# A change to a kernel

A Trainium2 kernel in raw Bass. Each change is traced through the code before it is run; then its result is given, and at the end why.

## The inputs

From the reference program:

~~~python
D_MODEL = 2048
BATCH = 1
SEQ = 128
DEPTH = 1
DEC_BATCH = 1
DEC_SEQ = 512
PAST_LEN = 128
GRID_W = 64
A_HEADS = 16
A_KV_HEADS = 4
A_GROUP = A_HEADS // A_KV_HEADS
A_HEAD_DIM = 64
A_WIDTH = A_HEADS * A_HEAD_DIM
A_KV_WIDTH = A_KV_HEADS * A_HEAD_DIM
WINDOW = 128
BLOCK = 128
ROPE_BASE = 10000.0
M_HEADS = 4
M_HEAD_DIM = 256
M_WIDTH = M_HEADS * M_HEAD_DIM
M_CHUNK = 64
EPS = 1e-6
NEG_INF = -1e30
SPLITS = (A_WIDTH, A_KV_WIDTH, A_KV_WIDTH, A_WIDTH,
          M_WIDTH, M_WIDTH, M_WIDTH, M_WIDTH, M_WIDTH, 4 * M_HEADS,
          D_MODEL, D_MODEL)
IN_WIDTH = sum(SPLITS)
kernel_name = 'hybrid_mlstm_swa_diffusion_step'
_drawn_inputs = setup_inputs
def setup_inputs(seed: int = 0) -> dict:
    key = jax.random.key(seed)
    ks = jax.random.split(key, 20)
    f32 = jnp.float32
    def nrm(k, shape, scale=1.0):
        return jax.random.normal(k, shape, f32) * scale
    H = M_HEADS
    forget_bias = jnp.linspace(3.0, 6.0, H, dtype=f32)
    zeros_h = jnp.zeros((H,), f32)
    b_gates = nrm(ks[13], (DEPTH, 4 * H), 0.01) + jnp.concatenate([zeros_h, forget_bias, zeros_h, forget_bias])[None, :]
    return {
        'x_prompt': nrm(ks[0], (BATCH, SEQ, D_MODEL)),
        'x_sample': nrm(ks[1], (DEC_BATCH, DEC_SEQ, D_MODEL)),
        'cache_k': nrm(ks[2], (DEC_BATCH, DEPTH, PAST_LEN, A_KV_HEADS, A_HEAD_DIM)),
        'cache_v': nrm(ks[3], (DEC_BATCH, DEPTH, PAST_LEN, A_KV_HEADS, A_HEAD_DIM)),
        'state_C': nrm(ks[4], (DEC_BATCH, DEPTH, 2, M_HEADS, M_HEAD_DIM, M_HEAD_DIM), 0.1),
        'state_n': nrm(ks[5], (DEC_BATCH, DEPTH, 2, M_HEADS, M_HEAD_DIM), 0.1),
        'state_m': nrm(ks[6], (DEC_BATCH, DEPTH, 2, M_HEADS)),
        'c': nrm(ks[7], (DEC_BATCH, D_MODEL)),
        'c_ctx': nrm(ks[8], (D_MODEL,)),
        'w_ada': nrm(ks[9], (DEPTH, D_MODEL, 3 * D_MODEL), 0.5 * D_MODEL ** -0.5),
        'b_ada': nrm(ks[10], (DEPTH, 3 * D_MODEL), 0.02),
        'norm_pre_w': 1.0 + nrm(ks[11], (DEPTH, D_MODEL), 0.02),
        'norm_post_w': 1.0 + nrm(ks[12], (DEPTH, D_MODEL), 0.02),
        'w_in': nrm(ks[14], (DEPTH, D_MODEL, IN_WIDTH), D_MODEL ** -0.5),
        'b_gates': b_gates,
        'mlstm_norm_w': 1.0 + nrm(ks[15], (DEPTH, M_WIDTH), 0.02),
        'attn_sink': nrm(ks[16], (DEPTH, A_HEADS), 0.5),
        'w_proj_a': nrm(ks[17], (DEPTH, M_WIDTH, D_MODEL), M_WIDTH ** -0.5),
        'w_proj_b': nrm(ks[18], (DEPTH, A_WIDTH, D_MODEL), A_WIDTH ** -0.5),
        'w_out': nrm(ks[19], (DEPTH, D_MODEL, D_MODEL), D_MODEL ** -0.5),
    }
def setup_inputs(seed=0):
    import zlib
    import numpy as np
    out = dict(_drawn_inputs(seed))
    spreads = {}
    factors = {'state_n': 4.036,
     'state_m': 2.704,
     'norm_post_w': 24.817,
     'mlstm_norm_w': 24.791,
     'attn_sink': 33.924,
     'cache_k': 5.813,
     'cache_v': 4.86}
    for name, (base, spread) in spreads.items():
        noise = np.random.default_rng([zlib.crc32(name.encode()), seed]).standard_normal(out[name].shape)
        drawn = base * np.exp(spread * noise) if base else spread * noise
        out[name] = __import__('jax').numpy.asarray(drawn.astype(out[name].dtype))
    for name, factor in factors.items():
        out[name] = (out[name] * factor).astype(out[name].dtype)
    return out
~~~

## The kernel

This version passes the check below. Parts that the changes do not touch are left out, as marked.

~~~python
from contextlib import ExitStack
import numpy as np
import concourse.bass as bass
from concourse import mybir
F32 = mybir.dt.float32
F32R = mybir.dt.float32r
ALU = mybir.AluOpType
ACT = mybir.ActivationFunctionType
AX_X = mybir.AxisListType.X
P = 128
D = 2048
KT = D // P
LAT, CTX = 512, 128
TOK = LAT + CTX
HALF_TOK = TOK // 2
NB = LAT // P
A_HEADS, KV_HEADS, HD = 16, 4, 64
M_HEADS, MD = 4, 256
EPS = 1e-6
# ... lines 20 to 22 left out
COL_M = 2560
COL_SCAN = 7680
COL_MERGE = 7696
RB_K, RB_V, RB_Z = 8, 10, 12
# ... lines 27 to 42 stand in the diff
        t[:, C_BAND + 512 * i:C_BAND + 512 * i + P] = lo
        t[:, C_BAND + 512 * i + 256:C_BAND + 512 * i + 384] = hi
    pos = np.arange(LAT)
    freq = np.float32(10000.0) ** (-np.arange(16, dtype=np.float32) / np.float32(16))
    for d in range(P):
        at = (pos // 64 if d % 64 < 32 else pos % 64).astype(np.float32)
# ... lines 49 to 52 left out
class Chain:
    def __init__(self, eng, sem):
        self.eng, self.sem, self.n, self.i, self.per = eng, sem, 0, 0, 0
    def link(self, ins):
        ins.then_inc(self.sem, 1)
        self.n += 1
        self.eng.wait_ge(self.sem, self.n + self.per * self.i)
    def enter(self, i, per):
        self.start, self.i, self.per = self.n, i, per
# ... lines 62 to 65 left out
def hybrid_layer(nc, x_prompt, x_sample, cache_k, cache_v, state_C, state_n, state_m, c, c_ctx, w_ada, b_ada,
                 norm_pre_w, norm_post_w, w_in, b_gates, mlstm_norm_w, attn_sink, w_proj_a, w_proj_b, w_out,
                 constants, y_prompt, y_sample, new_k, new_v, new_C, new_n, new_m):
    proj = nc.dram_tensor("proj_dram", (RB_ALL * P, TOK), F32, kind="Internal").ap()
    rrow = nc.dram_tensor("rrow_dram", (2 * M_HEADS, TOK), F32, kind="Internal").ap()
    gsum = nc.dram_tensor("gsum_dram", (P, 2 * D), F32, kind="Internal").ap()
    w_in_v = w_in[0].rearrange("(k p) n -> p k n", p=P)
    w_ada_v = w_ada[0].rearrange("(k p) n -> p k n", p=P)
# ... lines 74 to 76 left out
    with ExitStack() as ctx:
        def sb(name, shape, dt=F32):
            return ctx.enter_context(nc.sbuf_tensor(name, shape, dt))
        def sem(name):
            return ctx.enter_context(nc.semaphore(name))
        bank = [ctx.enter_context(nc.psum_tensor(f"bank{i}", [P, 512], F32)) for i in range(8)]
        ab = bank[4:8]
        XH = sb("XH", [P, KT, TOK], F32R)
        XL = sb("XL", [P, KT, TOK], F32R)
        Y = sb("Y", [P, KT, TOK])
        RAW = sb("RAW", [P, 4, 1024])
# ... lines 88 to 98 stand in the diff
        COLS = sb("COLS", [P, 5, 100])
        COLH = sb("COLH", [P, 5, 4])
        M0B = sb("M0B", [P, 2, M_HEADS])
        M0H = sb("M0H", [P, 2])
        MNH = sb("MNH", [P, 2])
        ENM = sb("ENM", [P, 5, 2])
        DEN = sb("DEN", [P, 2])
        ZERO = sb("ZERO", [P, 8])
        HP = sb("HP", [P, 1])
# ... lines 108 to 113 stand in the diff
            cursor[0] += n
            assert cursor[0] <= 11500, cursor[0]
            v = WORK[:, at:at + n]
            return v.rearrange(shape, **kw) if shape else v
        GI, GF, GT, GB, GM = (work(TOK) for _ in range(5))
        BIAS = work(2)
# ... lines 120 to 129 stand in the diff
        band = [AC[:, C_BAND - C_PERM + 512 * i:C_BAND - C_PERM + 512 * (i + 1)] for i in range(3)]
        cos, sin = AC[:, C_COS - C_PERM:C_SIN - C_PERM], AC[:, C_SIN - C_PERM:C_END - C_PERM]
        QT = work(2 * TOK, "p (c t) -> p c t", c=2)
        ZT = work(2 * TOK, "p (c t) -> p c t", c=2)
# ... lines 134 to 180 left out
        SSQ = work(20, "p (b n) -> p b n", b=5)
        SQS = work(512)
        OR = Y[:, :, :].rearrange("p k t -> p (k t)").rearrange("p (b n) -> p b n", b=5)
        XT = OR
        rows_in, const_in, x_in, aconst_in = sem("rows_in"), sem("const_in"), sem("x_in"), sem("aconst_in")
# ... lines 186 to 198 stand in the diff
        scan_in, scan_t, scan_e, scan_ln, scan_rows, scan_stored = (
            sem(n) for n in ("scan_in", "scan_t", "scan_e", "scan_ln", "scan_rows", "scan_stored"))
        cols_psum, cols_done = sem("cols_psum"), sem("cols_done")
        pads_zero, att_in, prep_psum, roped, kv_out, kvo_ready, ez_done = (
            sem(n) for n in ("pads_zero", "att_in", "prep_psum", "roped", "kv_out", "kvo_ready", "ez_done"))
        s_psum, neg_max, probs, probs_t, probs_t_sb, o_psum, o_ready, ot_psum, yb_done = (
            sem(n) for n in ("s_psum", "neg_max", "probs", "probs_t", "probs_t_sb", "o_psum", "o_ready", "ot_psum",
                             "yb_done"))
        ones_col, ml_in, ml_gates_in, ml_vt, ml_vt_sb, ml_s, ml_pre, ml_decay, ml_p, ml_sp, ml_pp, ml_w, ml_qs, ml_kw = (
            sem(n) for n in ("ones_col", "ml_in", "ml_gates_in", "ml_vt", "ml_vt_sb", "ml_s", "ml_pre", "ml_decay", "ml_p",
# ... lines 209 to 214 left out
        sig_done, merged = sem("sig_done"), sem("merged")
        m_hi, m_lo, gw_psum, gw_done = sem("m_hi"), sem("m_lo"), sem("gw_psum"), sem("gw_done")
        o_copied, o_sq, o_ms, o_root, o_y, stored = (
            sem(n) for n in ("o_copied", "o_sq", "o_ms", "o_root", "o_y", "stored"))
        xr_in = [sem(f"xr_in{i}") for i in range(5)]
        act_chain, dve_chain, pool_chain = sem("act_chain"), sem("dve_chain"), sem("pool_chain")
        block = ctx.enter_context(nc.Block())
        @block.sync
        def _(sp):
            sp.dma_start(CK[:, :], constants[:, 0:C_PERM]).then_inc(const_in, 16)
# ... lines 225 to 242 stand in the diff
                sp.dma_start(RAW[:, slot, :].rearrange("p (k n) -> p k n", k=k), src).then_inc(raw_in[slot], 16)
            def in_tile(t, i, col):
                for x in range(2):
# ... lines 246 to 259 stand in the diff
                sp.dma_start(AR[:, q % 2, :].rearrange("p (k n) -> p k n", k=2),
# ... lines 261 to 273 stand in the diff
            sp.wait_ge(gada_used, 32)
# ... lines 275 to 280 stand in the diff
                sp.wait_ge(kv_out, 32 * g + 16)
                rows = proj[bass.ds(HD * g + RB_K * P, HD), :]
                for e in range(2):
                    sp.dma_start(KK[HD * e:HD * e + HD, P:P + LAT], rows[:, 0:LAT]).then_inc(att_in, 16)
                sp.dma_start(QT, proj[bass.ds(256 * g, 256), :].rearrange("(c p) t -> p c t", p=P)).then_inc(att_in, 16)
                for e in range(2):
                    sp.dma_start(KK[HD * e:HD * e + HD, 768:896], rows[:, LAT:TOK]).then_inc(att_in, 16)
                    sp.dma_start(CKG[:, HD * e:HD * e + HD], cache_k[0, 0, :, g, :]).then_inc(att_in, 16)
                sp.dma_start(VVT[0:HD, :], proj[bass.ds(HD * g + RB_V * P, HD), :]).then_inc(att_in, 16)
# ... lines 290 to 293 left out
            with sp.Fori(0, 4) as g:
                for k in range(L1_TILES):
                    col = COL_MERGE + P * k + 2 * P * g if k < 2 else COL_M + P * (k - 2) + 10 * P * g
# ... lines 297 to 344 left out
            for b in range(5):
                sp.wait_ge(o_y, b + 1)
                dst = y_sample[0, b * P:(b + 1) * P, :] if b < NB else y_prompt[0]
                sp.dma_start(dst, OR[:, b, :]).then_inc(stored, 16)
# ... lines 349 to 352 left out
        def _(pool):
            chain = Chain(pool, pool_chain)
            nc.gpsimd.memset(HP[:, :], -0.5).then_inc(mnull, 1)
# ... lines 356 to 374 stand in the diff
                at = 32 * (r // 8)
                pool.dma_start(BIAS[at:at + 4, col:col + 1],
                               b_gates[0, r:r + 4].rearrange("(p o) -> p o", o=1)).then_inc(scan_in, 16)
            for r in range(2):
                pool.dma_start(M0R[32 * r:32 * r + 4, :],
                               state_m[0, 0, r].rearrange("(p o) -> p o", o=1)).then_inc(scan_in, 16)
# ... lines 381 to 394 stand in the diff
                        end = TOK - 1 if r == 0 else LAT
                        pool.dma_start(rrow[4 * r:4 * r + 4, :], GF[at:at + 4, :]).then_inc(scan_stored, 16)
                        pool.dma_start(new_m[0, 0, r].rearrange("(p o) -> p o", o=1),
# ... lines 398 to 404 stand in the diff
            chain.link(nc.gpsimd.memset(KK[:, 0:P], 0.0))
            nc.gpsimd.memset(KK[:, P + LAT:2 * P + LAT], 0.0).then_inc(pads_zero, 1)
            with pool.Fori(0, KV_HEADS) as g:
# ... lines 408 to 443 left out
            for b in range(5):
                if b == 3:
                    pool.wait_ge(lo_done, 2 * T_END)
                src = x_sample[0, b * P:(b + 1) * P, :] if b < NB else x_prompt[0]
                pool.dma_start(XRB[b], src).then_inc(xr_in[b], 16)
            pool.wait_ge(o_ms, 1)
            nc.gpsimd.tensor_tensor(RSTD[:, :], SS[:, :], HP[:, 0:1].to_broadcast([P, 5]), ALU.pow).then_inc(o_root, 1)
        @block.scalar
# ... lines 452 to 464 stand in the diff
                                               bank[2 * (t % 2) + n][:, 0:HALF_TOK], ACT.Copy)
                ins.then_inc(out_ready, 1)
            chain = Chain(act, act_chain)
            def sigmoid(out, z):
                chain.link(nc.scalar.activation(out, z, ACT.Exp, scale=-1.0))
                chain.link(nc.scalar.activation(out, out, ACT.Ln, bias=1.0))
# ... lines 471 to 499 stand in the diff
                    nc.scalar.activation(GB[0:36, :], GB[0:36, :], ACT.Ln, bias=1.0).then_inc(scan_ln, 1)
            with act.Fori(0, 4) as ch:
                for k in range(4):
# ... lines 503 to 505 left out
            with act.Fori(0, KV_HEADS) as kv:
# ... lines 507 to 516 left out
                def copy_pt(u):
# ... lines 518 to 520 left out
                    lo, cols = (P, 512) if u < 2 else (0, 512) if u < 8 else (0, P)
# ... lines 522 to 538 left out
            with act.Fori(0, M_HEADS) as h:
                chain.enter(h, 4)
                def decays():
                    act.wait_ge(ml_pre, h + 1)
                    for r in range(2):
                        for i in range(NB):
                            lo = p_at(r, i, i)
# ... lines 546 to 589 left out
            def out_squares(n, nst):
                for b in range(5):
# ... lines 592 to 594 left out
                    nc.scalar.activation(SQS, bank[b][:, :], ACT.Square,
                                         accum_out=SSQ[:, b, bass.ds(n + nst, 1)]).then_inc(o_sq, 1)
# ... lines 597 to 609 left out
        def _(dve):
            chain = Chain(dve, dve_chain)
            V = nc.vector
            def lo(i, per, gs):
                dve.wait_ge(hi_done, per * i + (gs + 1))
                V.tensor_tensor(WL[:, gs % 2, :], RAW[:, gs % 4, :], WH[:, gs % 2, :].bitcast(F32),
                                ALU.subtract).then_inc(lo_done, 1)
            dve.wait_ge(silu_e, 1)
# ... lines 618 to 663 stand in the diff
                    chain.link(V.tensor_scalar(GI[R, :], GI[R, :], BIAS[R, 0:1], None, ALU.add))
                    chain.link(V.tensor_scalar(GT[R, :], GF[R, :], BIAS[R, 1:2], None, ALU.add))
                    V.scalar_tensor_tensor(GB[R, :], GT[R, :], -1.0, GT[R, :], ALU.mult, ALU.min).then_inc(scan_t, 1)
                    dve.wait_ge(scan_ln, 1)
                    chain.link(V.scalar_tensor_tensor(GT[R, :], GT[R, :], 0.0, GB[R, :], ALU.min, ALU.subtract))
                    for r in range(2):
                        at = slice(32 * r, 32 * r + 4)
                        for c0, c1 in ((0, LAT), (LAT, TOK)):
                            cs = slice(c0, c1) if r == 0 else slice(c1 - 1, c0 - 1 if c0 else None, -1)
                            first = M0R[at, :] if c0 == 0 else 0.0
                            V.tensor_tensor_scan(GB[at, cs], GT[at, cs], GT[at, cs], 0.0, ALU.add, ALU.bypass)
                            chain.link(V.tensor_tensor_scan(GM[at, cs], GT[at, cs], GI[at, cs], first, ALU.add, ALU.max))
                    for r in range(2):
                        at = slice(32 * r, 32 * r + 4)
                        V.tensor_tensor(TA[at, :], GI[at, :], GB[at, :], ALU.subtract)
# ... lines 679 to 692 stand in the diff
                            acc = GACC[:, v, bass.ds(512 * ch, 512)]
                            at = 2 * q + k + 16 * v
                            ins = V.scalar_tensor_tensor(acc, AR[:, q % 2, 512 * k:512 * k + 512], VC[:, at:at + 1],
                                                         acc, ALU.mult, ALU.add)
                        if k == 0:
# ... lines 698 to 703 stand in the diff
                chain.enter(kv, PER_KV)
                def prepare():
                    dve.wait_ge(prep_psum, kv + 1)
# ... lines 707 to 899 left out
            def merge(i, u):
# ... lines 901 to 903 left out
                for gi in range(2):
                    for n in range(2):
                        cs = slice(n * HALF_TOK, (n + 1) * HALF_TOK)
# ... lines 907 to 921 left out
            def out_copy(n, nst):
                dve.wait_ge(w_used, 8 * n + (2 * T_OUT + 8 * nst + 8))
                for b in range(5):
                    cs = bass.ds(512 * n + 512 * nst, 512)
                    V.tensor_tensor(OR[:, b, cs], bank[b][:, :], GW[:, b // NB, cs], ALU.mult).then_inc(o_copied, 1)
            def gate_rows(j):
                dve.wait_ge(gw_psum, j + 1)
                cs = slice(512 * (j % 4), 512 * (j % 4) + 512)
# ... lines 930 to 948 left out
            for b in range(5):
                dve.wait_ge(xr_in[b], 16)
                V.scalar_tensor_tensor(OR[:, b, :], OR[:, b, :], RSTD[:, b:b + 1], XRB[b],
                                       ALU.mult, ALU.add).then_inc(o_y, 1)
        @block.tensor
        def _(pe):
            def transpose(out, in_, k=P):
                return pe.transpose(out, in_, ident[0:k, 0:k])
            pe.wait_ge(const_in, 16)
            pe.wait_ge(rows_in, 16 * 5)
# ... lines 959 to 999 stand in the diff
                for k in range(8):
                    if k_wait is not None:
                        pe.wait_ge(k_wait, k0 + k + 1)
                    for wi, (w, x) in enumerate(((wh, XH), (wh, XL), (wl, XH))):
                        for n in range(2):
                            ins = pe.matmul(banks[n][:, 0:HALF_TOK], w[:, k, :],
                                            x[:, k0 + k, n * HALF_TOK:(n + 1) * HALF_TOK],
# ... lines 1007 to 1032 stand in the diff
                def prepare():
                    pe.wait_ge(att_in, 11 * 16 * kv + 11 * 16)
                    pe.wait_ge(yb_done, 10 * kv + 1)
# ... lines 1036 to 1041 left out
                def scores(u):
# ... lines 1043 to 1049 left out
                    for e in range(2):
                        at = slice(HD * e, HD * e + HD)
# ... lines 1052 to 1218 left out
def kernel(**inputs):
# ... lines 1220 to 1223 left out
    for name in _INS:
        a = np.ascontiguousarray(inputs[name])
        arrays[f"in_{name}_dram"] = a
        args.append(nc.dram_tensor(f"in_{name}_dram", a.shape, mybir.dt.from_np(a.dtype), kind="ExternalInput").ap())
    arrays["constants_dram"] = shape_constants()
    args.append(nc.dram_tensor("constants_dram", (P, C_END), F32, kind="ExternalInput").ap())
    for i, shape in enumerate(_OUTS):
        args.append(nc.dram_tensor(f"out_{i}_dram", shape, F32, kind="ExternalOutput").ap())
# ... lines 1232 to 1234 left out
~~~

## The check

Each version is built for the chip and then run in the instruction-level simulator with its race detector on. The run must end, and the outputs must be finite and agree with the reference within bounds. A version can fail by a data race, a semaphore race, a deadlock, NaN or inf, wrong values, a read of memory that it has not written, or a refusal by the build. The simulator fills memory that was never written with NaN and refuses most reads of bytes that still belong to an earlier tile.

## Change 1, to the kernel above

~~~diff
--- before.py
+++ after.py
@@ -27,16 +27,33 @@
 RB_MQ, RB_MK, RB_MV, RB_MO, RB_MZ = 20, 28, 36, 44, 52
 RB_SCAN, RB_GA, RB_GB = 60, 61, 77
 RB_ALL = 93
-T_L0, T_L1, T_L2, T_MERGE, T_OUT, T_END = 5, 21, 69, 93, 109, 125
+T_L0, T_L1, T_L2, T_MERGE, T_OUT, T_END = 2, 18, 66, 90, 106, 122
 L1_TILES, L2_TILES = 12, 6
-ADA_USES = 16
-C_IDENT, C_TRIF, C_TRIB, C_PERM, C_BAND, C_COS, C_SIN, C_END = 0, 128, 256, 384, 512, 2048, 2560, 3072
+START_RAW, START_W = 6, 4
+START = []
+for _j in range(8):
+    START += [("ada", _j, _q) for _q in range(8)]
+    if _j >= 2:
+        START.append(("tiles", _j - 2, 0))
+START += [("tiles", 6, 0), ("tiles", 7, 0)]
+N_START = len(START)
+def start_at(kind, j, q=0):
+    return START.index((kind, j, q))
+def start_w(g):
+    return g % START_W if g < N_START - 2 else g - (N_START - 2)
+def start_w_free(g):
+    return max((p for p in range(g) if start_w(p) == start_w(g)), default=-1) + 1
+def start_raw_count(g):
+    return sum(16 if START[p][0] == "ada" else 32 for p in range(g % START_RAW, g + 1, START_RAW))
+WIDE_FREE = max(p for p in range(N_START) if start_w(p) >= 2) + 1
+C_IDENT, C_TRIF, C_TRIB, C_SEL, C_PERM, C_BAND, C_COS, C_SIN, C_END = 0, 128, 256, 384, 392, 520, 2056, 2568, 3080
 def shape_constants():
     t = np.zeros((P, C_END), np.float32)
     row, col = np.arange(P)[:, None], np.arange(P)[None, :]
     t[:, C_IDENT:C_IDENT + P] = row == col
     t[:, C_TRIF:C_TRIF + P] = np.where(row <= col, 0.0, NEG)
     t[:, C_TRIB:C_TRIB + P] = np.where(row >= col, 0.0, NEG)
+    t[0:4, C_SEL:C_SEL + 2] = np.array([[1, 0], [0, 1], [1, 0], [0, 1]], np.float32)
     t[:, C_PERM:C_PERM + P] = np.where(col % 32 < 16, -1.0 * (row == col + 16), 1.0 * (row == col - 16))
     left, right, full = np.where(col >= row, 0.0, NEG), np.where(col <= row, 0.0, NEG), np.full((P, P), NEG)
     for i, (lo, hi) in enumerate(((full, right), (left, right), (left, full))):
@@ -88,11 +105,12 @@
         WH = sb("WH", [P, 2, 1024], F32R)
         WL = sb("WL", [P, 2, 1024], F32R)
         OUTS = sb("OUTS", [P, 2, TOK])
-        CK = sb("CK", [P, 384])
+        CK = sb("CK", [P, C_PERM])
         ROWS = sb("ROWS", [88, P])
         VC = sb("VC", [P, 88])
         MODS = sb("MODS", [P, 32, 2])
         SCL = sb("SCL", [P, KT, 2])
+        CS = sb("CS", [P, KT, 4], F32R)
         ONES = sb("ONES", [P, P])
         SS = sb("SS", [P, 5])
         RSTD = sb("RSTD", [P, 5])
@@ -108,6 +126,7 @@
         WORK = sb("WORK", [P, 11500])
         ident = CK[:, 0:P]
         tri = [CK[:, P:2 * P], CK[:, 2 * P:3 * P]]
+        sel = CK[0:4, C_SEL:C_SEL + 2]
         cursor = [0]
         def work(n, shape=None, **kw):
             at = cursor[0]
@@ -120,10 +139,17 @@
         M0R = work(1)
         TA = work(TOK)
         AR = work(2048, "p (s n) -> p s n", s=2)
-        SQ = AR.rearrange("p s n -> p (s n)")
-        MR = work(1024, "p (u n) -> p u n", u=2)
+        MR = work(512)
+        SCN = work(TOK)
         cursor[0] = 11500 - 2 * D
         GACC = work(2 * D, "p (v n) -> p v n", v=2)
+        SQ = GACC[:, 0, :]
+        XTG = WORK[:, 0:4 * TOK].rearrange("p (k t) -> p k t", k=4)
+        start_raw = [RAW[:, s, :] for s in range(4)] + [AR[:, s, :] for s in range(2)]
+        wide_h = XH[:, 12:16, :].rearrange("p k t -> p (k t)")
+        wide_l = XL[:, 12:16, :].rearrange("p k t -> p (k t)")
+        start_wh = [WH[:, 0, :], WH[:, 1, :], wide_h[:, 0:1024], wide_h[:, 1024:2048]]
+        start_wl = [WL[:, 0, :], WL[:, 1, :], wide_l[:, 0:1024], wide_l[:, 1024:2048]]
         cursor[0] = 0
         AC = work(C_END - C_PERM)
         perm = AC[:, 0:P]
@@ -186,13 +212,18 @@
         m0_in, mnull = sem("m0_in"), sem("mnull")
         raw_in = [sem(f"raw_in{i}") for i in range(4)]
         gada_in = [sem(f"gada_in{i}") for i in range(2)]
-        mr_zero = sem("mr_zero")
-        silu_e, silu_done, rows_t, vc_done = sem("silu_e"), sem("silu_done"), sem("rows_t"), sem("vc_done")
-        ada_used, ada_row, ada_t, ada_out = sem("ada_used"), sem("ada_row"), sem("ada_t"), sem("ada_out")
+        start_in = [sem(f"start_in{i}") for i in range(START_RAW)]
+        start_hi, start_lo, start_used = sem("start_hi"), sem("start_lo"), sem("start_used")
+        tiles_done, tiles_out, tiles_spilled, scan_spilled = (
+            sem(n) for n in ("tiles_done", "tiles_out", "tiles_spilled", "scan_spilled"))
+        silu_e, silu_done, rows_t, vc_done, cs_done = (
+            sem(n) for n in ("silu_e", "silu_done", "rows_t", "vc_done", "cs_done"))
+        ada_row, ada_t, ada_out = sem("ada_row"), sem("ada_t"), sem("ada_out")
         gada_used, gacc_init, gacc_stored = sem("gada_used"), sem("gacc_init"), sem("gacc_stored")
         gacc_zero, gs_in, ones_set = sem("gacc_zero"), sem("gs_in"), sem("ones_set")
         sq_done, ms_done, rstd_done, xn_done = sem("sq_done"), sem("ms_done"), sem("rstd_done"), sem("xn_done")
-        scl_done, xt_psum, u_done, u_hi, u_lo = sem("scl_done"), sem("xt_psum"), sem("u_done"), sem("u_hi"), sem("u_lo")
+        scl_done, xt_psum, xt_out = sem("scl_done"), sem("xt_psum"), sem("xt_out")
+        u_done, u_hi, u_lo = sem("u_done"), sem("u_hi"), sem("u_lo")
         hi_done, lo_done, w_used = sem("hi_done"), sem("lo_done"), sem("w_used")
         out_ready = sem("out_ready")
         spilled = [sem(f"spilled{i}") for i in range(2)]
@@ -225,18 +256,27 @@
             for r0, src, n in ((0, c[0], 16), (16, c_ctx, 16), (32, norm_pre_w[0], 16), (48, b_ada[0, 0:4096], 32),
                                (80, mlstm_norm_w[0], 8)):
                 sp.dma_start(ROWS[r0:r0 + n, :], src.rearrange("(r p) -> r p", p=P)).then_inc(rows_in, 16)
-            def ada_chunk(ch):
-                for q in range(8):
-                    if not (isinstance(ch, int) and q < 4):
-                        sp.wait_ge(ada_used, 8 * ch + (q - 3))
-                    sp.dma_start(RAW[:, q % 4, :].rearrange("p (k n) -> p k n", k=2),
-                                 w_ada_v[:, 2 * q:2 * q + 2, bass.ds(512 * ch, 512)]).then_inc(raw_in[q % 4], 16)
-            ada_chunk(0)
+            def start_load(g):
+                kind, j, q = START[g]
+                s = g % START_RAW
+                if g >= START_RAW:
+                    sp.wait_ge(start_lo, g - START_RAW + 1)
+                if kind == "ada":
+                    col = 512 * (j // 2) + D * (j % 2)
+                    sp.dma_start(start_raw[s].rearrange("p (k n) -> p k n", k=2),
+                                 w_ada_v[:, 2 * q:2 * q + 2, col:col + 512]).then_inc(start_in[s], 16)
+                else:
+                    dst = start_raw[s][:, 0:768].rearrange("p (k n) -> p k n", k=2)
+                    sp.dma_start(dst[:, :, 0:256], w_in_v[:, 2 * j:2 * j + 2, 0:256]).then_inc(start_in[s], 16)
+                    sp.dma_start(dst[:, :, 256:384], w_in_v[:, 2 * j:2 * j + 2, COL_SCAN:COL_SCAN + P])\
+                        .then_inc(start_in[s], 16)
+            for g in range(4):
+                start_load(g)
             for b in range(5):
                 src = x_sample[0, b * P:(b + 1) * P, :] if b < NB else x_prompt[0]
                 sp.dma_start(XT[:, b, :], src).then_inc(x_in, 16)
-            with sp.Fori(1, 8) as ch:
-                ada_chunk(ch)
+            for g in range(4, N_START):
+                start_load(g)
             def w_half(g_base, g, slot, src, k=8):
                 if g_base is not None:
                     sp.wait_ge(lo_done, g_base)
@@ -246,14 +286,13 @@
                     g = 2 * t + x
                     slot = g % 4
                     if isinstance(i, int) and g + i < 4:
-                        sp.wait_ge(ada_used, 64 + g - 3)
+                        sp.wait_ge(start_lo, max(p for p in range(N_START) if p % START_RAW == slot) + 1)
                         lo = None
                     else:
                         lo = 2 * i + (g - 3)
                     w_half(lo, g, slot, w_in_v[:, 8 * x:8 * x + 8, bass.ds(col, P)])
-            in_tile(0, 0, COL_SCAN)
-            for t in range(1, T_L0):
-                in_tile(t, 0, P * (t - 1))
+            for t in range(T_L0):
+                in_tile(t, 0, P * (t + 2))
             def gada_half(ch, q):
                 if not (isinstance(ch, int) and q < 2):
                     sp.wait_ge(gada_used, 8 * ch + (q - 1))
@@ -261,13 +300,13 @@
                              w_ada_v[:, 2 * q:2 * q + 2, bass.ds(512 * ch + 4096, 512)]).then_inc(gada_in[q % 2], 16)
             def l0_body(ch):
                 for k in range(4):
-                    in_tile(T_L0 + k, 4 * ch, 512 * ch + P * (T_L0 - 1 + k))
+                    in_tile(T_L0 + k, 4 * ch, 512 * ch + P * (4 + k))
                     gada_half(ch, 2 * k)
                     gada_half(ch, 2 * k + 1)
-            sp.wait_ge(sq_done, 5)
+            sp.wait_ge(start_lo, N_START)
             l0_body(0)
             sp.wait_ge(scan_stored, 16 * 4)
-            sp.wait_ge(cols_done, 1)
+            sp.wait_ge(scan_rows, 1)
             sp.dma_start(AC, constants[:, C_PERM:C_END]).then_inc(aconst_in, 16)
             with sp.Fori(1, 4) as ch:
                 l0_body(ch)
@@ -275,6 +314,8 @@
             sp.dma_start(gsum, GACC.rearrange("p v n -> p (v n)")).then_inc(gacc_stored, 16)
             def attention_loads(g):
                 sp.wait_ge(gacc_stored, 16)
+                sp.wait_ge(cols_done, 1)
+                sp.wait_ge(tiles_spilled, 16 * 2)
                 sp.wait_ge(spilled[0], 16 * ((T_L1 + 1) // 2))
                 sp.wait_ge(spilled[1], 16 * (T_L1 // 2))
                 sp.wait_ge(yb_done, 10 * g + 1)
@@ -356,19 +397,12 @@
             for n, (s, used) in enumerate(((yb_done, 1), (kv_out, 16), (ml_ya, 1), (ml_state_out, 16),
                                            (merged, 1), (o_sq, 1))):
                 nc.gpsimd.memset(ZERO[:, n:n + 1], 0.0).then_inc(s, used)
-            nc.gpsimd.memset(MR, 0.0).then_inc(mr_zero, 1)
             pool.dma_start(M0B[:, :, :].rearrange("p r h -> p (r h)"),
                            state_m[0, 0].rearrange("r h -> (r h)").partition_broadcast(P)).then_inc(m0_in, 16)
             def spill(t, i, row):
                 pool.wait_ge(out_ready, i + (t + 1))
                 pool.dma_start(proj[bass.ds(row * P, P), :], OUTS[:, t % 2, :]).then_inc(spilled[t % 2], 16)
             nc.gpsimd.memset(ONES[:, :], 1.0).then_inc(ones_set, 1)
-            nc.gpsimd.memset(GACC, 0.0).then_inc(gacc_zero, 1)
-            pool.wait_ge(gacc_zero, 1)
-            for v in range(2):
-                pool.dma_start(GACC[0:1, v, :], b_ada[0:1, 4096:6144]).then_inc(gacc_init, 16)
-            for a in (GI, GF, TA):
-                chain.link(nc.gpsimd.memset(a[0:100, :], 0.0))
             chain.link(nc.gpsimd.memset(BIAS[0:36, :], 0.0))
             chain.link(nc.gpsimd.memset(M0R[0:36, :], 0.0))
             for r, tile, col in ((0, GI, 0), (4, GF, 1), (8, GI, 0), (12, GF, 1)):
@@ -381,14 +415,26 @@
             pool.wait_ge(mnull, 1)
             pool.wait_ge(ms_done, 1)
             nc.gpsimd.tensor_tensor(RSTD[:, :], SS[:, :], HP[:, 0:1].to_broadcast([P, 5]), ALU.pow).then_inc(rstd_done, 1)
-            spill(0, 0, RB_SCAN)
-            pool.wait_ge(spilled[0], 16)
+            pool.wait_ge(sq_done, 5)
+            nc.gpsimd.memset(GACC, 0.0).then_inc(gacc_zero, 1)
+            pool.wait_ge(gacc_zero, 1)
+            for v in range(2):
+                pool.dma_start(GACC[0:1, v, :], b_ada[0:1, 4096:6144]).then_inc(gacc_init, 16)
+            pool.wait_ge(u_lo, KT)
+            for a in (GI, GF, TA):
+                chain.link(nc.gpsimd.memset(a[0:100, :], 0.0))
+            for i in range(2):
+                pool.wait_ge(tiles_out, i + 1)
+                pool.dma_start(proj[i * P:(i + 1) * P, :], OUTS[:, i, :]).then_inc(tiles_spilled, 16)
+            pool.wait_ge(tiles_out, 3)
+            pool.dma_start(proj[RB_SCAN * P:RB_SCAN * P + 16, :], SCN[0:16, :]).then_inc(scan_spilled, 16)
+            pool.wait_ge(scan_spilled, 16)
             for r, tile in ((0, GI), (4, GF), (8, GI), (12, GF)):
                 at = 32 * (r // 8)
                 pool.dma_start(tile[at:at + 4, :], proj[RB_SCAN * P + r:RB_SCAN * P + r + 4, :]).then_inc(scan_in, 16)
-            for t in range(1, T_L0):
-                spill(t, 0, t - 1)
-                if t == 2:
+            for t in range(T_L0):
+                spill(t, 0, t + 2)
+                if t == 0:
                     pool.wait_ge(scan_rows, 1)
                     for r in range(2):
                         at = 32 * r
@@ -398,7 +444,7 @@
                                        GM[at:at + 4, end:end + 1]).then_inc(scan_stored, 16)
             with pool.Fori(0, 4) as ch:
                 for k in range(4):
-                    spill(T_L0 + k, 4 * ch, 4 * ch + (T_L0 - 1 + k))
+                    spill(T_L0 + k, 4 * ch, 4 * ch + (4 + k))
             pool.wait_ge(gacc_stored, 16)
             pool.wait_ge(scan_stored, 16 * 4)
             pool.wait_ge(cols_done, 1)
@@ -452,13 +498,17 @@
         def _(act):
             def hi(i, per, gs):
                 slot = gs % 4
-                act.wait_ge(raw_in[slot], 4 * per * i + 16 * (ADA_USES + gs // 4 + 1))
-                if not (isinstance(i, int) and gs < 2):
+                act.wait_ge(raw_in[slot], 4 * per * i + 16 * (gs // 4 + 1))
+                if isinstance(i, int) and per * i + gs < 2:
+                    act.wait_ge(start_used, N_START - 1 + gs)
+                else:
                     act.wait_ge(w_used, per * i + (gs - 1))
                 nc.scalar.activation(WH[:, gs % 2, :], RAW[:, slot, :], ACT.Copy).then_inc(hi_done, 1)
             def evac(i, t):
                 act.wait_ge(w_used, 2 * i + (2 * t + 2))
-                if not (isinstance(i, int) and t + i < 2):
+                if isinstance(i, int) and t + i < 2:
+                    act.wait_ge(tiles_spilled, 16 * (t + 1))
+                else:
                     act.wait_ge(spilled[t % 2], 8 * i + 16 * (t // 2))
                 for n in range(2):
                     ins = nc.scalar.activation(OUTS[:, t % 2, n * HALF_TOK:(n + 1) * HALF_TOK],
@@ -471,29 +521,66 @@
                 return nc.scalar.activation(out, out, ACT.Exp, scale=-1.0)
             act.wait_ge(rows_in, 16 * 5)
             nc.scalar.activation(OUTS[0:32, 0, 0:P], ROWS[0:32, :], ACT.Sigmoid).then_inc(silu_e, 1)
-            for b in range(5):
-                act.wait_ge(x_in, 16 * 5)
-                if b:
-                    act.wait_ge(sq_done, b)
-                nc.scalar.activation(SQ, XT[:, b, :], ACT.Square, accum_out=SS[:, b:b + 1]).then_inc(sq_done, 1)
-            act.wait_ge(scl_done, 1)
-            for k in range(KT):
-                act.wait_ge(xt_psum, k + 1)
-                if k >= 2:
-                    act.wait_ge(u_lo, k - 1)
-                nc.scalar.activation(OUTS[:, k % 2, 0:LAT], bank[2 * (k % 2)][:, :], ACT.Identity,
+            def start_hi_part(g):
+                kind, j, q = START[g]
+                s, n = g % START_RAW, 1024 if kind == "ada" else 768
+                act.wait_ge(start_in[s], start_raw_count(g))
+                if start_w_free(g):
+                    act.wait_ge(start_used, start_w_free(g))
+                nc.scalar.activation(start_wh[start_w(g)][:, 0:n], start_raw[s][:, 0:n], ACT.Copy).then_inc(start_hi, 1)
+            def transposed_x(c, f):
+                act.wait_ge(xt_psum, 5 * c + f + 1)
+                if c:
+                    act.wait_ge(u_lo, 4 * c)
+                if f < 4:
+                    ins = nc.scalar.activation(XTG[:, f, 0:LAT], bank[7][:, :], ACT.Copy)
+                else:
+                    ins = nc.scalar.activation(XTG[:, :, LAT:TOK], bank[7][:, :].rearrange("p (k t) -> p k t", k=4), ACT.Copy)
+                ins.then_inc(xt_out, 1)
+            def modulate(c, i):
+                k = 4 * c + i
+                act.wait_ge(scl_done, c + 1)
+                act.wait_ge(xt_out, 5 * c + 5)
+                nc.scalar.activation(XTG[:, i, 0:LAT], XTG[:, i, 0:LAT], ACT.Identity,
                                      bias=MODS[:, k, 0:1], scale=SCL[:, k, 0:1])
-                nc.scalar.activation(OUTS[:, k % 2, LAT:TOK], bank[2 * (k % 2) + 1][:, 0:CTX], ACT.Identity,
+                nc.scalar.activation(XTG[:, i, LAT:TOK], XTG[:, i, LAT:TOK], ACT.Identity,
                                      bias=MODS[:, k, 1:2], scale=SCL[:, k, 1:2]).then_inc(u_done, 1)
-                if k == 8:
-                    hi(0, 0, 0)
-            act.wait_ge(u_lo, KT)
+            def tiles_evac(i):
+                act.wait_ge(tiles_done, i + 1)
+                for n in range(2):
+                    cs = slice(n * HALF_TOK, (n + 1) * HALF_TOK)
+                    out, rows = (OUTS[:, i, cs], slice(0, P)) if i < 2 else (SCN[0:16, cs], slice(0, 16))
+                    ins = nc.scalar.activation(out, bank[2 * i + n][rows, 0:HALF_TOK], ACT.Copy)
+                ins.then_inc(tiles_out, 1)
+            for g in range(N_START):
+                kind, j, q = START[g]
+                if g == 4:
+                    for b in range(5):
+                        act.wait_ge(x_in, 16 * 5)
+                        if b:
+                            act.wait_ge(sq_done, b)
+                        nc.scalar.activation(SQ, XT[:, b, :], ACT.Square, accum_out=SS[:, b:b + 1]).then_inc(sq_done, 1)
+                if g == N_START - 1:
+                    for i in range(4):
+                        modulate(3, i)
+                start_hi_part(g)
+                for c in range(4):
+                    for f in range(5):
+                        if g == start_at("ada", 2 * c + 1, 2 + f) + 2:
+                            transposed_x(c, f)
+                    for i in range(4):
+                        if c < 3 and g == start_at("ada", 2 * c + 2, 4 + i):
+                            modulate(c, i)
+            hi(0, 0, 0)
+            tiles_evac(0)
+            tiles_evac(1)
             hi(0, 0, 1)
+            tiles_evac(2)
             for t in range(1, T_L0):
                 hi(0, 0, 2 * t)
                 evac(0, t - 1)
                 hi(0, 0, 2 * t + 1)
-                if t == 2:
+                if t == 1:
                     act.wait_ge(scan_t, 1)
                     nc.scalar.activation(GB[0:36, :], GB[0:36, :], ACT.Exp).then_inc(scan_e, 1)
                     act.wait_ge(scan_e, 1)
@@ -618,46 +705,73 @@
             V.tensor_tensor(ROWS[0:32, :], ROWS[0:32, :], OUTS[0:32, 0, 0:P], ALU.mult).then_inc(silu_done, 1)
             dve.wait_ge(rows_t, 1)
             V.tensor_copy(VC[:, :], bank[7][:, 0:88]).then_inc(vc_done, 1)
-            dve.wait_ge(sq_done, 5)
-            V.tensor_scalar(SS[:, :], SS[:, :], 1.0 / D, EPS, ALU.mult, ALU.add).then_inc(ms_done, 1)
-            dve.wait_ge(rstd_done, 1)
-            for b in range(5):
-                V.tensor_scalar(XT[:, b, :], XT[:, b, :], RSTD[:, b:b + 1], None, ALU.mult).then_inc(xn_done, 1)
-            def mod_row(i, u):
-                dve.wait_ge(ada_used, 16 * i + 8 * (u + 1))
-                V.tensor_copy(MR[0:2, u, :], bank[4 + u][0:2, :]).then_inc(ada_row, 1)
-            def mod_columns(i, c):
-                dve.wait_ge(ada_t, 2 * i + (c + 1))
-                V.tensor_copy(MODS[:, bass.ds(8 * i + 4 * c, 4), :],
-                              bank[6 + c % 2][:, :].rearrange("p (n v) -> p n v", v=P)[:, :, 0:2]).then_inc(ada_out, 1)
-            dve.wait_ge(mr_zero, 1)
-            mod_row(0, 0)
-            mod_row(0, 1)
-            mod_columns(0, 0)
-            with dve.Fori(1, 4) as i:
-                for u in range(2):
-                    mod_row(i, u)
-                    mod_columns(i, u - 1)
-            mod_columns(0, 7)
-            dve.wait_ge(ada_out, 8)
+            dve.wait_ge(vc_done, 1)
             for v in range(2):
-                ins = V.tensor_tensor(MODS[:, 0:32, v], MODS[:, 0:32, v], VC[:, 48:80], ALU.add)
+                ins = V.tensor_copy(CS[:, :, v], VC[:, 16 * v:16 * v + 16])
             chain.link(ins)
             for v in range(2):
-                ins = V.scalar_tensor_tensor(SCL[:, :, v], MODS[:, 16:32, v], 1.0, VC[:, 32:48], ALU.add, ALU.mult)
-            ins.then_inc(scl_done, 1)
-            for k in range(KT):
+                ins = V.tensor_tensor(CS[:, :, 2 + v], VC[:, 16 * v:16 * v + 16], CS[:, :, v].bitcast(F32), ALU.subtract)
+            ins.then_inc(cs_done, 1)
+            def start_lo_part(g):
+                n = 1024 if START[g][0] == "ada" else 768
+                dve.wait_ge(start_hi, g + 1)
+                V.tensor_tensor(start_wl[start_w(g)][:, 0:n], start_raw[g % START_RAW][:, 0:n],
+                                start_wh[start_w(g)][:, 0:n].bitcast(F32), ALU.subtract).then_inc(start_lo, 1)
+            def mod_row(j):
+                dve.wait_ge(start_used, start_at("ada", j, 7) + 1)
+                if j:
+                    dve.wait_ge(ada_t, j)
+                V.tensor_copy(MR[0:4, :], bank[6][0:4, :]).then_inc(ada_row, 1)
+            def mod_columns(j):
+                c = j // 2
+                at = 4 * c + 16 * (j % 2)
+                dve.wait_ge(ada_t, j + 1)
+                for v in range(2):
+                    ins = V.tensor_tensor(MODS[:, at:at + 4, v],
+                                          bank[7][:, 0:8].rearrange("p (n v) -> p n v", v=2)[:, :, v],
+                                          VC[:, 48 + at:52 + at], ALU.add)
+                ins.then_inc(ada_out, 1)
+                if j % 2:
+                    dve.wait_ge(ada_out, j + 1)
+                    for v in range(2):
+                        ins = V.scalar_tensor_tensor(SCL[:, 4 * c:4 * c + 4, v], MODS[:, at:at + 4, v], 1.0,
+                                                     VC[:, 32 + 4 * c:36 + 4 * c], ALU.add, ALU.mult)
+                    ins.then_inc(scl_done, 1)
+            def split_u(k):
                 dve.wait_ge(u_done, k + 1)
-                V.tensor_copy(XH[:, k, :], OUTS[:, k % 2, :]).then_inc(u_hi, 1)
+                if k >= 12:
+                    dve.wait_ge(start_used, WIDE_FREE)
+                V.tensor_copy(XH[:, k, :], XTG[:, k % 4, :]).then_inc(u_hi, 1)
                 dve.wait_ge(u_hi, k + 1)
-                V.tensor_tensor(XL[:, k, :], OUTS[:, k % 2, :], XH[:, k, :].bitcast(F32), ALU.subtract).then_inc(u_lo, 1)
-                if k == 9:
-                    lo(0, 0, 0)
+                V.tensor_tensor(XL[:, k, :], XTG[:, k % 4, :], XH[:, k, :].bitcast(F32), ALU.subtract).then_inc(u_lo, 1)
+            for g in range(N_START):
+                if g == 4:
+                    dve.wait_ge(sq_done, 5)
+                    V.tensor_scalar(SS[:, :], SS[:, :], 1.0 / D, EPS, ALU.mult, ALU.add).then_inc(ms_done, 1)
+                if g == 5:
+                    dve.wait_ge(rstd_done, 1)
+                    for b in range(5):
+                        V.tensor_scalar(XT[:, b, :], XT[:, b, :], RSTD[:, b:b + 1], None, ALU.mult).then_inc(xn_done, 1)
+                if g == N_START - 1:
+                    mod_row(7)
+                    mod_columns(7)
+                    for k in range(12, KT):
+                        split_u(k)
+                start_lo_part(g)
+                for j in range(8):
+                    if j < 7 and g == start_at("ada", j, 7) + 1:
+                        mod_row(j)
+                    if j < 7 and g == start_at("ada", j + 1, 3):
+                        mod_columns(j)
+                for k in range(12):
+                    if g == start_at("ada", 2 * (k // 4) + 2, 4 + k % 4) + 1:
+                        split_u(k)
+            lo(0, 0, 0)
             lo(0, 0, 1)
             for t in range(1, T_L0):
                 for x in range(2):
                     lo(0, 0, 2 * t + x)
-                if t == 2:
+                if t == 1:
                     R = slice(0, 36)
                     dve.wait_ge(scan_in, 16 * 10)
                     dve.wait_ge(pool_chain, 5)
@@ -679,14 +793,15 @@
                         V.tensor_scalar(TA[64 + 32 * r:68 + 32 * r, :], GM[at, :], -1.0, None, ALU.mult)
                         ins = V.tensor_tensor(GF[at, :], GB[at, :], GM[at, :], ALU.subtract)
                     ins.then_inc(scan_rows, 1)
-                if t == 4:
-                    dve.wait_ge(cols_psum, 1)
-                    V.tensor_copy(COLS[:, :, :], ab[0][:, 0:500].rearrange("p (b c) -> p b c", b=5)).then_inc(cols_done, 1)
             dve.wait_ge(gacc_init, 32)
-            with dve.Fori(0, 4) as ch:
+            def gate_chunk(ch):
                 chain.enter(ch, PER_GATE)
                 for q in range(8):
                     lo(ch, 8, 2 * T_L0 + q)
+                    if isinstance(ch, int) and q == 2:
+                        dve.wait_ge(cols_psum, 1)
+                        V.tensor_copy(COLS[:, :, :], ab[0][:, 0:500].rearrange("p (b c) -> p b c", b=5))\
+                            .then_inc(cols_done, 1)
                     dve.wait_ge(gada_in[q % 2], 64 * ch + 16 * (q // 2 + 1))
                     for k in range(2):
                         for v in range(2):
@@ -698,6 +813,10 @@
                             chain.link(ins)
                     ins.then_inc(gada_used, 1)
                     dve.wait_ge(gada_used, 8 * ch + (q + 1))
+            gate_chunk(0)
+            chain.n = chain.start
+            with dve.Fori(1, 4) as ch:
+                gate_chunk(ch)
                 chain.leave(4)
             dve.wait_ge(aconst_in, 16)
             with dve.Fori(0, KV_HEADS) as kv:
@@ -959,41 +1078,65 @@
             pe.wait_ge(silu_done, 1)
             transpose(bank[7][:, 0:88], ROWS[:, :], 88).then_inc(rows_t, 1)
             pe.wait_ge(vc_done, 1)
-            def mod_columns(i, c, first):
-                pe.wait_ge(ada_row, 2 * i + (c + 1))
-                if not first:
-                    pe.wait_ge(ada_out, 2 * i + (c - 1))
+            def mod_columns(j):
+                pe.wait_ge(ada_row, j + 1)
+                if j % 2:
+                    pe.wait_ge(xt_out, 5 * (j // 2) + 5)
+                elif j:
+                    pe.wait_ge(ada_out, j)
                 for n in range(4):
-                    ins = transpose(bank[6 + c % 2][:, n * P:(n + 1) * P], MR[:, c % 2, n * P:(n + 1) * P])
+                    ins = pe.matmul(bank[7][:, 2 * n:2 * n + 2], MR[0:4, n * P:(n + 1) * P], sel, start=True, stop=True)
                 ins.then_inc(ada_t, 1)
-            def mod_chunk(i, u, first):
-                if not first:
-                    pe.wait_ge(ada_row, 2 * i + (u - 1))
-                for q in range(8):
-                    pe.wait_ge(raw_in[q % 4], 64 * i + 16 * (2 * u + q // 4 + 1))
-                    wv = RAW[:, q % 4, :].rearrange("p (k n) -> p k n", k=2)
-                    for k in range(2):
-                        kt = 2 * q + k
-                        ins = pe.matmul(bank[4 + u][0:2, :], VC[:, kt:kt + 17:16], wv[:, k, :],
-                                        start=(kt == 0), stop=(kt == KT - 1))
-                    ins.then_inc(ada_used, 1)
-                    if q == 1 and not (first and u == 0):
-                        mod_columns(i, u - 1, first)
-            for u in range(2):
-                mod_chunk(0, u, True)
-            with pe.Fori(1, 4) as i:
-                for u in range(2):
-                    mod_chunk(i, u, False)
-            mod_columns(0, 7, False)
-            pe.wait_ge(xn_done, 5)
-            for k in range(KT):
-                if k >= 2:
-                    pe.wait_ge(u_done, k - 1)
-                for b in range(5):
-                    out = bank[2 * (k % 2)][:, b * P:(b + 1) * P] if b < NB else bank[2 * (k % 2) + 1][:, 0:P]
-                    ins = transpose(out, XT[:, b, k * P:(k + 1) * P])
+            def transposed_x(c, f):
+                if f == 0:
+                    pe.wait_ge(ada_out, 2 * c + 1)
+                else:
+                    pe.wait_ge(xt_out, 5 * c + f)
+                pe.wait_ge(xn_done, 5)
+                for i in range(4):
+                    b, k = (i, 4 * c + f) if f < 4 else (NB, 4 * c + i)
+                    ins = transpose(bank[7][:, i * P:(i + 1) * P], XT[:, b, k * P:(k + 1) * P])
                 ins.then_inc(xt_psum, 1)
-            pe.wait_ge(u_done, KT)
+            def mod_piece(g, j, q):
+                if q == 0 and j:
+                    pe.wait_ge(ada_row, j)
+                pe.wait_ge(start_lo, g + 1)
+                for k in range(2):
+                    kt = 2 * q + k
+                    for wi, w in enumerate((start_wh[start_w(g)], start_wl[start_w(g)])):
+                        ins = pe.matmul(bank[6][0:4, :], CS[:, kt, :], w[:, 512 * k:512 * k + 512],
+                                        start=(kt == 0 and wi == 0), stop=(kt == KT - 1 and wi == 1))
+                ins.then_inc(start_used, 1)
+            def start_tiles(g, m):
+                pe.wait_ge(start_lo, g + 1)
+                wh, wl = start_wh[start_w(g)], start_wl[start_w(g)]
+                for k in range(2):
+                    kt = 2 * m + k
+                    if m == 5 and k == 1:
+                        mod_columns(7)
+                    pe.wait_ge(u_lo, kt + 1)
+                    for i in range(3):
+                        cs = slice(384 * k + P * i, 384 * k + P * i + P)
+                        for wi, (w, x) in enumerate(((wh, XH), (wh, XL), (wl, XH))):
+                            for n in range(2):
+                                ins = pe.matmul(bank[2 * i + n][:, 0:HALF_TOK], w[:, cs],
+                                                x[:, kt, n * HALF_TOK:(n + 1) * HALF_TOK],
+                                                start=(kt == 0 and wi == 0), stop=(kt == KT - 1 and wi == 2))
+                        if kt == KT - 1:
+                            ins.then_inc(tiles_done, 1)
+                if kt < KT - 1:
+                    ins.then_inc(start_used, 1)
+            pe.wait_ge(cs_done, 1)
+            for g in range(N_START):
+                kind, j, q = START[g]
+                if kind == "ada":
+                    mod_piece(g, j, q)
+                    if q == 1 and j:
+                        mod_columns(j - 1)
+                    if j % 2 and 2 <= q < 7:
+                        transposed_x(j // 2, q - 2)
+                else:
+                    start_tiles(g, j)
             def product(banks, wslot, k0, kk, first, last, k_wait=None):
                 wh = WH[:, wslot, :].rearrange("p (k n) -> p k n", k=8)
                 wl = WL[:, wslot, :].rearrange("p (k n) -> p k n", k=8)
@@ -1007,26 +1150,30 @@
                                             start=(first and k == 0 and wi == 0), stop=(last and k == 7 and wi == 2))
                 return ins
             def half(i2, i, t, x, k_wait=None):
-                if x == 0 and not (isinstance(i, int) and t + i < 2):
-                    pe.wait_ge(out_ready, i + (t - 1))
+                if x == 0:
+                    if isinstance(i, int) and t + i < 2:
+                        pe.wait_ge(tiles_out, i + t + 1)
+                    else:
+                        pe.wait_ge(out_ready, i + (t - 1))
                 pe.wait_ge(lo_done, i2 + (2 * t + x + 1))
                 ins = product(bank[2 * (t % 2):2 * (t % 2) + 2], x, 8 * x, 8, x == 0, x == 1, k_wait)
                 ins.then_inc(w_used, 1)
-            for x in range(2):
-                half(0, 0, 0, x, u_lo)
-            for t in range(1, T_L0):
+            for t in range(T_L0):
                 for x in range(2):
-                    if t == 4 and x == 0:
-                        pe.wait_ge(scan_rows, 1)
-                        for b in range(5):
-                            ins = transpose(ab[0][:, 100 * b:100 * b + 100], TA[0:100, b * P:(b + 1) * P], 100)
-                        ins.then_inc(cols_psum, 1)
                     half(0, 0, t, x)
-            pe.wait_ge(cols_done, 1)
-            with pe.Fori(0, 4) as ch:
+            def l0_chunk(ch):
                 for k in range(4):
                     for x in range(2):
+                        if isinstance(ch, int) and k == 1 and x == 0:
+                            pe.wait_ge(scan_rows, 1)
+                            for b in range(5):
+                                ins = transpose(ab[0][:, 100 * b:100 * b + 100], TA[0:100, b * P:(b + 1) * P], 100)
+                            ins.then_inc(cols_psum, 1)
                         half(8 * ch, 4 * ch, T_L0 + k, x)
+            l0_chunk(0)
+            with pe.Fori(1, 4) as ch:
+                l0_chunk(ch)
+            pe.wait_ge(cols_done, 1)
             pe.wait_ge(aconst_in, 16)
             pe.wait_ge(pads_zero, 1)
             with pe.Fori(0, KV_HEADS) as kv:
~~~

### Trace

1. Hunks in order.
- Constants: T_L0 5→2 and the other bounds, the START schedule and its helpers, C_SEL; every column after it shifts by 8.
- Buffers: CK 392 wide, new CS (F32R), `sel`, MR 512, SCN, SQ moved into GACC, XTG over WORK 0:2560, wide weight slots in XH/XL[12:16].
- Semaphores: start_in, start_hi, start_lo, start_used, tiles_*, scan_spilled, cs_done, xt_out; ada_used and mr_zero leave.
- SP: start_load through six raw slots, in_tile offsets, waits on start_lo, scan_rows and tiles_spilled.
- Pool: the GACC and GI/GF/TA memsets move, new spills of three tiles, spill rows shift.
- ACT: hi and evac waits for the first two, start_hi_part, transposed_x, modulate, tiles_evac.
- DVE: CS split, start_lo_part, mod_row/mod_columns, split_u, gate_chunk peeled.
- PE: mod_piece, start_tiles, mod_columns through bank 7, bank 6 accumulation, COLS transposes moved into l0_chunk(0).

2. Schedule numbers. ada 0 is g 0-7, ada 1 is 8-15, ada 2 is 16-23, tiles 0 is 24, ada 3 is 25-32, tiles 1 is 33, ada 4 is 34-41, ada 6 is 52-59, tiles 4 is 60, ada 7 is 61-68, tiles 5/6/7 are 69/70/71. N_START = 72. start_w is g%4 below 70; g 70→0 and g 71→1. The wide slots are last used at g 66 and 67, so WIDE_FREE = 68.

3. Raw slots. A load of g≥6 waits `start_lo, g - START_RAW + 1`, that is, DVE has read g-6, and DVE itself waited for ACT's read through start_hi. PE no longer reads raw data. Tile loads add 32 and ada loads 16, as start_raw_count sums. Slots 4 and 5 are AR, and gada_half starts only after `sp.wait_ge(start_lo, N_START)`. Ordered.

4. Space in WORK. 3200 for five TOK arrays, then BIAS, M0R, TA to 3843, AR to 5891, MR to 6403, SCN to 7043; GACC starts at 7404. XTG covers 0:2560, that is, GI, GF, GT, GB. Is the memset of GI early? `pool.wait_ge(u_lo, KT)` precedes it. SQ in GACC ends with `pool.wait_ge(sq_done, 5)` before GACC's memset.

5. First trips for a hang. PE at g=10 (transposed_x(0,0)) wants ada_out 1; DVE issues mod_columns(0) at g=11, after start_lo 12, which needs start_hi 12, which needs start_used 8. PE has already given 11. PE at g=14, f=4, wants xt_out 4; ACT gives it after hi of g=15, which needs start_used 12. PE has given 15. PE at g=17 mod_columns(1) wants xt_out 5, issued by ACT at g=16. These advance.

6. Middle trip. tiles 0 (g=24) wants u_lo 1 and 2. ACT modulate(0,0) at g=20 needs scl_done 1 from DVE at g=19, which needs ada_t 2 from PE at g=17. DVE split_u(0) and (1) come at g=21 and 22. At c=1, ACT at g=29 waits u_lo 4; split_u(3) came at DVE g=24. XTG is therefore free before it is overwritten.

7. Late trip. ACT at g=71 first runs modulate(3,i), needing scl_done 4. DVE at g=71 runs mod_row(7) on start_used 69 (PE g=68), then mod_columns(7) on ada_t 8, issued by PE inside g=69 at k=1 after ada_row 8 and xt_out 20. ACT gives xt_out 20 at its g=69. split_u(12..15) waits start_used 68, so PE has left the wide slots before XH[12:16] is written. No cycle up to here.

8. PSUM. Bank 6: PE's next row set waits `ada_row, j`, after DVE's copy. Bank 7: transposed_x waits ada_out 2c+1, and mod_columns waits ada_out or xt_out. Tiles use banks 0-5, disjoint from both. start=True opens each group, one group per bank, so the has_written clear over a whole bank, which the Trainium skill describes under PSUM, harms nothing. Operands: CS and the weights are both F32R, MR and sel are both F32 from partition 0.

9. MODS, SCL, CS. DVE waits on its own ada_out before SCL reads MODS, and `chain.link(ins)` stands between the two CS halves. The Trainium skill warns (VectorE, on the DRAIN) that same-engine read-after-write needs a semaphore; both have one.

10. End of the start phase: how high does start_used go? mod_piece gives one for each of 64 ada pieces. start_tiles gives one under `if kt < KT - 1: ins.then_inc(start_used, 1)`. After its k loop kt is 2m+1: 1, 3, ..., 13 for m=0..6, which is 7 increments. For m=7, kt is 15, so there is none; that call increments tiles_done three times instead. Total 64 + 7 = 71.

11. Who waits beyond 71? hi has `act.wait_ge(start_used, N_START - 1 + gs)` for `per * i + gs < 2`. hi(0,0,0) waits 71, met after tiles 6 and right for WH slot 0. hi(0,0,1) has per=0, i=0, gs=1, so it waits 72.
Could another increment supply it? start_used is a new name, so no unchanged left-out line can raise it, and the changed PE code contains only the two places counted. tiles_done is a different semaphore. The value stays at 71.

12. Consequence. ACT runs tiles_evac(0) and (1) and then stands at hi(0,0,1). PE's half(0,0,0,1) waits lo_done 2; DVE's lo(0,0,1) waits hi_done 2, which ACT never gives. Pool waits tiles_out 3 behind the same ACT queue, so scan_spilled and all later stages never come. SP stalls on lo_done and later waits. Every engine blocks, on every schedule.

13. Remaining places. start_lo reaches 72, so SP passes that wait. tiles_evac reads banks 0-5 only after tiles_done. The DVE gate peel sets `chain.n = chain.start` before its Fori; Chain.leave is left out, but the gate instructions lie after the block and cannot be reached first.

14. Forecast: the pieces up to g=71 look ordered and legal, so no race or refusal is expected ahead of it. The run should stop with ACT waiting for start_used 72 while only 71 increments exist. This is certain from the printed counts, and it ranks first as a hang.

Verdict before the run: it deadlocks (chance of passing: 3 in 100).

### Result

The version deadlocked.

~~~text
DeadlockException: Deadlock detected!
simulate(): machine quiescent with 46 timeline(s) still parked — deadlock:
  core 0 I-1027: parked on SemWait { wait: SyncWait { sync_type: semaphore, id: 122, ant_name: Some("tiles_out"), wait_mode: sem_ge_imm, wait_value: Some(3), wait_reg: None }, receive_overhead_ns: 8 }
  core 0 I-1782: parked on SemWait { wait: SyncWait { sync_type: semaphore, id: 120, ant_name: Some("start_used"), wait_mode: sem_ge_imm, wait_value: Some(72), wait_reg: None }, receive_overhead_ns: 8 }
  core 0 I-221: parked on SemWait { wait: SyncWait { sync_type: semaphore, id: 150, ant_name: Some("lo_done"), wait_mode: sem_ge_imm, wait_value: Some(2), wait_reg: None }, receive_overhead_ns: 0 }
  core 0 I-2986: parked on SemWait { wait: SyncWait { sync_type: semaphore, id: 149, ant_name: Some("hi_done"), wait_mode: sem_ge_imm, wait_value: Some(2), wait_reg: None }, receive_overhead_ns: 7 }
  core 0 I-5270: parked on SemWait { wait: SyncWait { sync_type: semaphore, id: 150, ant_name: Some("lo_done"), wait_mode: sem_ge_imm, wait_value: Some(2), wait_reg: None }, receive_overhead_ns: 29 }
[cut]
~~~

## Trying a fix

Steps 10 to 12 found it: I-1782 waits for start_used 72, while 71 increments exist. The last piece raises tiles_done instead, so hi can use its 3. A neighbouring count slips too: evac's 16 on tiles_spilled can mix increments of two DMAs; only 32 proves either.

~~~diff
--- before.py
+++ after.py
@@ -501,5 +501,5 @@
                 act.wait_ge(raw_in[slot], 4 * per * i + 16 * (gs // 4 + 1))
                 if isinstance(i, int) and per * i + gs < 2:
-                    act.wait_ge(start_used, N_START - 1 + gs)
+                    act.wait_ge(*((tiles_done, 3) if gs else (start_used, N_START - 1)))
                 else:
                     act.wait_ge(w_used, per * i + (gs - 1))
@@ -508,5 +508,5 @@
                 act.wait_ge(w_used, 2 * i + (2 * t + 2))
                 if isinstance(i, int) and t + i < 2:
-                    act.wait_ge(tiles_spilled, 16 * (t + 1))
+                    act.wait_ge(tiles_spilled, 16 * 2)
                 else:
                     act.wait_ge(spilled[t % 2], 8 * i + 16 * (t // 2))
~~~

The third tiles_done follows PE's last read of WH and WL slot 1, and no ACT result is needed for it. Both OUTS spills are issued before Pool waits for tiles_out 3, so waiting for 32 adds no cycle. It also covers the next evac of OUTS slot 1. What remains is risk from code never reached before, especially left-out lines that may rest on the old odd T_L0 and T_L1. Chance of passing: 76 in 100.

The patched version passed the check.

The pass confirms that a wait for three increments of `tiles_done` can be met and guards slot 1. "no ACT result is needed for it" is false: those matmuls need ACT's `start_hi` and `u_done`, both given earlier. This cures the hang, untried on a chip. It gives up overlap of the slot 0 `evac` with the second spill. No run tested the `tiles_spilled` hunk alone.

## Why change 1 failed

The deciding rule comes from the code: a wait above the total of all increments never ends. Before the change, `hi` skipped the wait for its first two slots, since the ada pieces were multiplied straight from RAW and nothing had used WH. The Trainium skill's TensorE page says that matmuls complete in program order, so the third `tiles_done` still guards the overwrite. A chip would hang too, since the count is fixed by the program (not run).

The trace in hindsight. The forecast of the hang was right; steps 10 and 11 decided it.

Step 8 is false where it says "one group per bank": `mod_columns` issues four matmuls with `start=True, stop=True` into bank 7, so that bank holds four groups. They are harmless because none accumulates over several matmuls.

Step 1 lists `tiles_*`, and no later step tests `tiles_spilled`. Two DMAs may be in flight on it, and `act.wait_ge(tiles_spilled, 16 * (t + 1))` at t = 0 can pass on mixed increments. The second DMA's increments are ordered neither after that wait nor after the increments it counted. The patched version waits for the full 32; the hang had kept ACT from reaching that line, so no run shows this fault by itself.

The message bears out step 12's stalls of Pool and of the waits for `lo_done`. Step 13 sets aside `Chain.leave` as left out.

To carry over. When a new wait takes its value from a schedule's length, add up every increment that the producer really issues, including the last trip that signals another semaphore instead.
